# A change to a kernel

A Trainium2 kernel in Tile. Each change is traced through the code before it is run; then its result is given, and at the end why.

## The inputs

From the reference program:

~~~python
D_MODEL = 1024
BATCH = 1
SEQ = 256
DEPTH = 2
GRID_W = 64
CTX_LEN = 256
EPS = 1e-6
GLA_HEADS = 4
GLA_DK = 64
GLA_DV = 128
GLA_GATE_RANK = 16
GLA_GATE_NORM = 16.0
GLA_CHUNK = 64
MLA_HEADS = 4
MLA_NOPE = 128
MLA_ROPE = 64
MLA_V = 128
MLA_Q_RANK = 256
MLA_KV_RANK = 128
MLA_SCALE = (MLA_NOPE + MLA_ROPE) ** -0.5
ROPE_BASE = 10000.0
Q_BLOCK = 128
GLA_QK_W = GLA_HEADS * GLA_DK
GLA_V_W = GLA_HEADS * GLA_DV
MLA_V_W = MLA_HEADS * MLA_V
D_MIX = GLA_V_W + MLA_V_W
IN_PARTS = (('gla_q', GLA_QK_W), ('gla_k', GLA_QK_W), ('gla_v', GLA_V_W),
            ('gla_gf', GLA_GATE_RANK), ('gla_gb', GLA_GATE_RANK), ('gla_r', GLA_V_W),
            ('mla_cq', MLA_Q_RANK), ('mla_ckv', MLA_KV_RANK), ('mla_kr', MLA_ROPE))
D_IN = sum(w for _, w in IN_PARTS)
ALL_PARTS = tuple(n for n, _ in IN_PARTS)
CTX_STATE_PARTS = ('gla_k', 'gla_v', 'gla_gf', 'gla_gb', 'mla_ckv', 'mla_kr')
D_FF_DENSE = 2816
N_EXPERTS = 8
TOP_K = 2
D_FF_EXPERT = 3584
N_MOE = DEPTH // 2
def setup_inputs(seed: int = 0) -> dict:
    key = jax.random.key(seed)
    ks = iter(jax.random.split(key, 32))
    nrm = lambda shape, scale: jax.random.normal(next(ks), shape, jnp.float32) * scale
    gain = lambda shape: 1.0 + 0.02 * jax.random.normal(next(ks), shape, jnp.float32)
    D = D_MODEL
    return {
        'x': nrm((BATCH, SEQ, D), 1.0),
        'c': nrm((BATCH, D), 1.0),
        'ctx': nrm((BATCH, CTX_LEN, D), 1.0),
        'c_ctx': nrm((D,), 1.0),
        'w_mod': nrm((DEPTH, D, 6 * D), 0.5 * D ** -0.5),
        'b_mod': nrm((DEPTH, 6 * D), 0.02),
        'ln1_g': gain((DEPTH, D)),
        'ln2_g': gain((DEPTH, D)),
        'w_in': nrm((DEPTH, D, D_IN), D ** -0.5),
        'w_gla_g2': nrm((DEPTH, 2, GLA_GATE_RANK, GLA_QK_W), GLA_GATE_RANK ** -0.5),
        'b_gla_g2': nrm((DEPTH, 2, GLA_QK_W), 0.1),
        'gla_norm_g': gain((DEPTH, GLA_DV)),
        'mla_q_norm_g': gain((DEPTH, MLA_Q_RANK)),
        'w_uq': nrm((DEPTH, MLA_Q_RANK, MLA_HEADS * (MLA_NOPE + MLA_ROPE)), MLA_Q_RANK ** -0.5),
        'mla_kv_norm_g': gain((DEPTH, MLA_KV_RANK)),
        'w_ukv': nrm((DEPTH, MLA_KV_RANK, MLA_HEADS * (MLA_NOPE + MLA_V)), MLA_KV_RANK ** -0.5),
        'w_out': nrm((DEPTH, D_MIX, D), D_MIX ** -0.5),
        'ffn_w_gate': nrm((N_DENSE, D, D_FF_DENSE), D ** -0.5),
        'ffn_w_up': nrm((N_DENSE, D, D_FF_DENSE), D ** -0.5),
        'ffn_w_down': nrm((N_DENSE, D_FF_DENSE, D), D_FF_DENSE ** -0.5),
        'router_w': nrm((N_MOE, D, N_EXPERTS), D ** -0.5),
        'exp_w_gate': nrm((N_MOE, N_EXPERTS, D, D_FF_EXPERT), D ** -0.5),
        'exp_w_up': nrm((N_MOE, N_EXPERTS, D, D_FF_EXPERT), D ** -0.5),
        'exp_w_down': nrm((N_MOE, N_EXPERTS, D_FF_EXPERT, D), D_FF_EXPERT ** -0.5),
        'final_norm_g': gain((D,)),
    }
def setup_inputs(seed=0):
    import zlib
    import numpy as np
    out = dict(_drawn_inputs(seed))
    spreads = {}
    factors = {'ln1_g': 4.993,
     'ln2_g': 4.263,
     'b_gla_g2': 4.007,
     'gla_norm_g': 6.498,
     'mla_q_norm_g': 8.0,
     'mla_kv_norm_g': 8.0,
     'final_norm_g': 2.855}
    for name, (base, spread) in spreads.items():
        noise = np.random.default_rng([zlib.crc32(name.encode()), seed]).standard_normal(out[name].shape)
        drawn = base * np.exp(spread * noise) if base else spread * noise
        out[name] = jnp.asarray(drawn.astype(out[name].dtype))
    for name, factor in factors.items():
        out[name] = (out[name] * factor).astype(out[name].dtype)
    return out
~~~

## The kernel

This version passes the check below. Parts that the changes do not touch are left out, as marked.

~~~python
from contextlib import ExitStack
import numpy as np
import concourse.bass as bass
import concourse.tile as tile
from concourse import mybir
from concourse._compat import with_exitstack
F32 = mybir.dt.float32
F32R = mybir.dt.float32r
U8 = mybir.dt.uint8
U32 = mybir.dt.uint32
I32 = mybir.dt.int32
AF = mybir.ActivationFunctionType
ALU = mybir.AluOpType
AX = mybir.AxisListType
PSUM = bass.MemoryType.PSUM
P = 128
KD = 8
EPS = 1e-6
BS = [64, 32, 16, 8, 4, 2, 1]
NLEV = len(BS)
SCALE = 192.0 ** -0.5
FT0 = 22
PARTS = [(0, 8), (8, 8), (16, 6)]
NE = 8
NCH = 7
LOGEXP = "natural_log_exp_and_others"
(C_O32, C_ID, C_BC, C_ONE, C_S32, C_M256, C_M128, C_PERM, C_DUP, C_DUPS, C_COS, C_SIN, C_END) = (
    0, 32, 160, 672, 800, 832, 864, 896, 1024, 1152, 1280, 1536, 1792)
M_TRI, M_IOTA, M_FOLD, M_SLOT, M_END = 0, 128, 488, 496, 500
NS, MORE = 96, 1
V_BM, V_LN1, V_LN2, V_FIN, V_GLA, V_QN, V_KVN, V_C, V_END = 0, 96, 112, 128, 136, 138, 142, 144, 160
G_TM, G_KM, G_MK, G_END = 0, 1920, 2176, 2560
Q_W, K_W, E_W = 64 * NLEV, 64 * (NLEV - 1), 960
@with_exitstack
def backbone(ctx: ExitStack, tc: tile.TileContext, io, out, dbg=None, upto="all"):
    nc = tc.nc
    dbg = dbg or {}
    def dump(name, ap):
        if name in dbg:
            nc.sync.dma_start(dbg[name], ap)
    def pool(stack, name, bufs=1, **kw):
        return stack.enter_context(tc.tile_pool(name=name, bufs=bufs, reuse_waits="tile", **kw))
# ... lines 43 to 47 left out
    def bank(name, tag="pj"):
        return ps.tile([P, 512], F32, tag=tag, name=name, bufs=2)
    def log_exp_set():
        tc.keep_in_program_order(nc.scalar.preload_act_table_set(LOGEXP))
    log_exp_set()
    vec = cst.tile([P, V_END], F32, name="vec")
    nc.sync.dma_start(vec, io["vecs"])
    cf = cst.tile([P, C_END], F32, name="cf")
    nc.sync.dma_start(cf[:, :C_ID], io["cst"][:, :C_ID])
    ident = cf[:, C_ID:C_ID + P]
    one = cst.tile([P, 1], F32, name="one")
    nc.vector.memset(one, 1.0)
    eps = cst.tile([P, 1], F32, name="eps")
    nc.vector.memset(eps, EPS)
    def x_tile(name):
        return xp.tile([P, KD, 512], F32, tag="x", name=name)
    modT = [cst.tile([P, 48, 2], F32, name=f"modT{i}") for i in range(2)]
    lnneg = cst.tile([P, 40], F32, name="lnneg")
    nc.vector.tensor_scalar(lnneg, vec[:, V_LN1:V_GLA], -0.5, None, op0=ALU.mult)
    gneg = cst.tile([P, 8], F32, name="gneg")
    nc.vector.tensor_scalar(gneg, vec[:, V_GLA:V_C], -0.5, None, op0=ALU.mult)
    cs = cst.tile([P, KD, 38], F32, name="cs")
    nc.gpsimd.memset(cs, 0.0)
    sg = cst.tile([P, 16], F32, name="sg")
    def log_sigmoid(o, x):
        nc.scalar.activation(o, x, AF.Abs)
        nc.scalar.activation(o, o, AF.Exp, scale=-1.0)
        nc.scalar.activation(o, o, AF.Ln, bias=one)
        nc.vector.scalar_tensor_tensor(o, x, 0.0, o, op0=ALU.min, op1=ALU.subtract)
    cvec = vec[:, V_C:V_END]
    log_sigmoid(sg, cvec)
    nc.scalar.activation(sg, sg, AF.Exp)
    nc.vector.tensor_mul(cs[:, :, 6:8], cvec.rearrange("p (v k) -> p k v", v=2), sg.rearrange("p (v k) -> p k v", v=2))
    def mm3(o, ah, al, bh, bl, first, last):
        nc.tensor.matmul(o, ah, bh, start=first, stop=False)
        nc.tensor.matmul(o, ah, bl, start=False, stop=False)
        pe_last[:] = [nc.tensor.matmul(o, al, bh, start=False, stop=last).ins]
    def split(src, hi, lo, eng=None):
        nc.scalar.activation(hi, src, AF.Copy)
        (eng or nc.vector).tensor_sub(lo, src, hi.bitcast(F32))
    def rstd_of(ms, n, tp, tag, preload=False):
        ln = tp.tile([P, n], F32, tag="n1", name=f"ln_{tag}", bufs=1)
        if preload:
            log_exp_set()
        ins = nc.scalar.activation(ln, ms, AF.Ln, bias=eps)
        if preload:
            tc.keep_in_program_order(ins)
        y = tp.tile([P, n], F32, tag="n2", name=f"y_{tag}", bufs=1)
        moe_in["exp"] = nc.scalar.activation(y, ln, AF.Exp, scale=-0.5).ins
        a = tp.tile([P, n], F32, tag="n1", name=f"a_{tag}", bufs=1)
        nc.vector.scalar_tensor_tensor(a, ms, EPS, y, op0=ALU.add, op1=ALU.mult)
        nc.vector.tensor_mul(a, a, y)
        r = tp.tile([P, n], F32, tag="n3", name=f"r_{tag}", bufs=1)
        nc.vector.scalar_tensor_tensor(r, a, -3.0, y, op0=ALU.add, op1=ALU.mult)
        return r
    def token_sums(sq, nt, n, col, tag):
        q = n // 4
        st_ = bank(f"st_{tag}", "t0")[:, :q]
        for k in range(nt):
            s = sq(k)
            for j in range(4):
                nc.tensor.matmul(st_[32 * j:32 * j + 32], cf[:, col:col + 32], s[:, q * j:q * j + q],
                                 start=k == 0, stop=k == nt - 1)
        return st_
    def token_rs(st_, tp, tag, preload=False):
        q = st_.shape[1]
        rq = rstd_of(st_, q, tp, tag, preload)
        bc = bank(f"ms_{tag}", "t0")[:, :4 * q]
        for j in range(4):
            nc.tensor.matmul(bc[:, q * j:q * j + q], cf[:, C_BC + P * j:C_BC + P * j + P], rq, start=True, stop=True)
        return bc
    def x_sums(xT, tag, sq):
        def square(k):
            s = sq(k)
            if k % 2:
                nc.scalar.activation(s, xT[:, k], AF.Square)
            else:
                nc.vector.tensor_mul(s, xT[:, k], xT[:, k])
            return s
        return token_sums(square, KD, 512, C_O32, tag)
    def x_rs(st_, r, tp, tag, preload=False):
        nc.scalar.activation(r, token_rs(st_, tp, tag, preload), AF.Copy)
        return r
    def scales(layer, which, later=False):
        a = cst.tile([P, 8, 2], F32, tag="A", name=f"A{layer}{which}", bufs=2)
# ... lines 133 to 135 left out
        def fill_in(h):
            nc.vector.scalar_tensor_tensor(a[:, h], m[:, o + 8 + h.start:o + 8 + h.stop, :], 1.0,
                                           ln[:, h, None].to_broadcast([P, 4, 2]), op0=ALU.add, op1=ALU.mult)
# ... lines 139 to 143 left out
    def hl_tiles(name):
        hi = [hm.tile([P, 4, 512], F32R, tag="hi", name=f"{name}hi{i}", bufs=2) for i in range(2)]
        lo = [hm.tile([P, 4, 512], F32R, tag="lo", name=f"{name}lo{i}", bufs=2) for i in range(2)]
        def at(tiles):
            get = lambda k: tiles[k // 4][:, k % 4]
            get.whole = tiles
            return get
        return at(hi), at(lo)
    def modulated(xT, n, rs, a, b, hi, lo, tp, tag, ks=range(KD)):
        for k in ks:
            f = tp.tile([P, 512], F32, tag="f", name=f"f_{tag}{k}", bufs=5)
            ws = [slice(256 * s, 256 * s + 256) for s in range(n // 256)]
            if k % 2:
                nc.gpsimd.tensor_mul(f[:, :n], xT[:, k, :n], rs)
                for s, w in enumerate(ws):
                    nc.scalar.activation(f[:, w], f[:, w], AF.Identity, bias=b[:, k, s:s + 1], scale=a[:, k, s:s + 1])
                split(f[:, :n], hi(k)[:, :n], lo(k)[:, :n])
                continue
            for s, w in enumerate(ws):
                nc.vector.scalar_tensor_tensor(f[:, w], xT[:, k, w], a[:, k, s:s + 1], rs[:, w],
                                               op0=ALU.mult, op1=ALU.mult)
                nc.scalar.activation(hi(k)[:, w], f[:, w], AF.Identity, bias=b[:, k, s:s + 1])
                nc.vector.scalar_tensor_tensor(lo(k)[:, w], f[:, w], b[:, k, s:s + 1], hi(k)[:, w].bitcast(F32),
                                               op0=ALU.add, op1=ALU.subtract)
# ... lines 168 to 172 left out
    stream = pool(pre, "stream")
    def raw_tile(shape, name):
        return stream.tile(shape, F32, tag="raw", name=name, bufs=2)
    def w_split(src, n, name, eng=None, shape=None):
        hi = stream.tile([P, KD, P], F32R, tag="whi", name=f"{name}h", bufs=2)[:, :n]
        lo = stream.tile([P, KD, P], F32R, tag="wlo", name=f"{name}l", bufs=2)[:, :n]
        if shape:
            hi, lo = (v.rearrange("p (j k) c -> p j k c", **shape) for v in (hi, lo))
        split(src, hi, lo, eng)
        return hi, lo
    def mod_turn(m, chunks):
        layer, c = chunks[0]
        pm = stream.tile([P, 512], F32, tag="pm", name=f"pm{layer}_{c}", bufs=1)
        nc.scalar.activation(pm, m, AF.Copy)
        for s in range(4):
            pe_last[:] = [nc.tensor.transpose(m[:, s * P:(s + 1) * P], pm[:, s * P:(s + 1) * P], ident).ins]
        n = 2 * len(chunks)
        red = stream.tile([P, 4, 8], F32, tag="red", name=f"red{layer}_{c}", bufs=1)[:, :, :n]
        nc.vector.tensor_reduce(red, m.rearrange("p (s j r) -> p s r j", s=4, j=4)[:, :, :n, :], axis=AX.X, op=ALU.add)
        for i, (layer, c) in enumerate(chunks):
            bm = vec[:, V_BM + 48 * layer + 4 * c:V_BM + 48 * layer + 4 * c + 4]
            nc.vector.tensor_add(modT[layer][:, 4 * c:4 * c + 4, :], red[:, :, 2 * i:2 * i + 2],
                                 bm[:, :, None].to_broadcast([P, 4, 2]))
    def mod_group(chunks, src=None, tag="pj"):
        m = bank(f"mod{chunks[0][0]}_{chunks[0][1]}", tag)
        big = src is not None
        for i, (layer, c) in enumerate(chunks):
            at = 6 - 2 * i
            for h in range(2 if big else 4):
                n = 4 if big else 2
                raw = (src or stream).tile([P, n, 512], F32, tag="rm", name=f"rm{layer}_{c}_{h}", bufs=None if big else 2)
                w = io["w_mod"][layer, c]
                if big:
                    nc.sync.dma_start(raw.rearrange("p (h j) f -> p h j f", h=2),
                                      w[2 * h:2 * h + 2].rearrange("h p j f -> p h j f"))
                else:
                    nc.sync.dma_start(raw, w[h])
                for j in range(n):
                    k = n * h + j
                    g = k % 4
                    ins = nc.tensor.matmul(m[32 * g:32 * g + 32, :], cs[:, k, at:at + 32], raw[:, j, :],
                                           start=i == 0 and k < 4, stop=i == len(chunks) - 1 and k >= 4)
            pe_last[:] = [ins.ins]
            yield
        mod_turn(m, chunks)
        yield
    def mod_chunks(layer, groups, src=None):
        for g in groups:
            yield from mod_group([(layer, c) for c in g], src)
    def drain(steps):
        for _ in steps:
            pass
    xT = x_tile("x0")
    for h in range(2):
        nc.sync.dma_start(xT[:, 4 * h:4 * h + 4], io["xT"][:, 4 * h:4 * h + 4])
    nc.sync.dma_start(cf[:, C_ID:C_ONE], io["cst"][:, C_ID:C_ONE])
    rs0 = glc.tile([P, 512], F32, tag="tmr", name="rs0", bufs=1)
    boot = ExitStack()
    start = boot.enter_context(tc.tile_pool(name="start", bufs=6, side=SIDE_R, reuse_waits="tile"))
    x_rs(x_sums(xT, "l0", lambda k: start.tile([P, 512], F32, tag="sq", name=f"sq0{k}", bufs=2)), rs0, start, "l0")
    drain(mod_group([(0, 0), (0, 2)], start, "t2"))
    w_first = []
    def load_first(i):
        w_first.append(raw_tile([P, 2, KD, P], f"rw0_{2 * i}"))
        nc.sync.dma_start(w_first[i], io["w_in"][0, i].rearrange("p (j k c) -> p j k c", j=2, c=P))
    load_first(0)
    tmr = glc.tile([P, 2, E_W], F32R, tag="tmr", name="tmr", bufs=1)
    kmr = glc.tile([P, 2, P], F32R, name="kmr")
    mask = glc.tile([P, 6, 64], U8, name="mask")
    def gla_constants(tp):
        raw = tp.tile([P, G_KM], F32, tag="gcr", name="gcr", bufs=1)
        nc.sync.dma_start(raw, io["gcst"][:, G_TM:G_KM])
        nc.gpsimd.tensor_copy(tmr.rearrange("p a b -> p (a b)"), raw)
        raw = tp.tile([P, G_KM], F32, tag="gcr", name="gcr2", bufs=1)[:, :G_END - G_KM]
        nc.sync.dma_start(raw, io["gcst"][:, G_KM:])
        nc.gpsimd.tensor_copy(kmr.rearrange("p a b -> p (a b)"), raw[:, :G_MK - G_KM])
        nc.gpsimd.tensor_copy(mask.rearrange("p a b -> p (a b)"), raw[:, G_MK - G_KM:])
    def layer_mix(layer, xT, x_src, fill, end, begun=None):
        ctx_on = layer == 0
        NQ = 512 if ctx_on else 256
        with ExitStack() as ll:
            tmp = pool(ll, f"tmp{layer}")
            short = ll.enter_context(ExitStack())
            act = pool(short, f"act{layer}")
            w2 = act.tile([P, 512], F32, tag="w2", name="w2", bufs=1)
            nc.sync.dma_start(w2[64:97], io["w2"][:, layer])
            kc = act.tile([P, 512], F32, tag="kc", name="kc", bufs=1)
            cq = act.tile([P, 2, 512], F32, name="cq")
            ckv = act.tile([P, 512], F32, name="ckv")
# ... lines 262 to 266 left out
                def cut(p_, i):
                    hi, lo = w_split(w_first[p_][:, :, 4 * i:4 * i + 4], KD, f"w0_{p_}{i}", shape=dict(j=2))
                    return [(hi[:, j], lo[:, j]) for j in range(2)]
                def part(w, ts_, i, js):
                    for j in js:
                        k = 4 * i + j
                        for t in ts_:
                            hi, lo = w[t % 2 if len(w) == 2 else t]
                            mm3(oo[t], hi[:, j, :], lo[:, j, :], hhi(k), hlo(k), k == 0, k == KD - 1)
                def ordered(f, *args):
                    with tc.issue_after(pe_last[0]):
                        f(*args)
# ... lines 279 to 296 left out
                def rest():
                    part(w, range(4), 1, range(4))
                    yield from oo
# ... lines 300 to 360 left out
            if layer == 0:
                nc.sync.dma_start(cf[:, C_ONE:], io["cst"][:, C_ONE:])
                with tc.tile_pool(name="gcr", bufs=1, reuse_waits="tile") as gcr:
# ... lines 364 to 370 left out
            with ExitStack() as gl:
                g1p = pool(gl, f"gla{layer}")
                *gates, cross = gla_states(layer, g1p, tmp, kq, vt, kc, w2)
                go = g1p.tile([P, 4, NQ], F32, name=f"go{layer}")
                def latents(i):
                    o = proj(9 + i if i else 5, NQ if i else 512)
                    if i:
                        nc.scalar.activation(cq[:, i - 1, :NQ], o, AF.Copy)
                    else:
                        nc.scalar.activation(ckv, o, AF.Copy)
                        norm_kv()
                    if i == 2:
                        norm_q()
                def sq_of(src, n, tag):
                    s = tmp.tile([P, n], F32, tag="sq", name=f"sq_{tag}", bufs=2)
                    nc.scalar.activation(s, src, AF.Square)
                    return s
                def norm_kv():
                    st_ = token_sums(lambda k: sq_of(ckv, 512, f"ck{layer}"), 1, 512, C_M128, f"ck{layer}")
                    r = token_rs(st_, tmp, f"ck{layer}")
                    nc.vector.scalar_tensor_tensor(ckv, ckv, gneg[:, 6 + layer:7 + layer], r, op0=ALU.mult, op1=ALU.mult)
                def norm_q():
                    st_ = token_sums(lambda k: sq_of(cq[:, k, :NQ], NQ, f"cq{layer}{k}"), 2, NQ, C_M256, f"cq{layer}")
                    r = token_rs(st_, tmp, f"cq{layer}")
                    for k in range(2):
                        g = gneg[:, 2 + 2 * layer + k:3 + 2 * layer + k]
                        nc.vector.scalar_tensor_tensor(cq[:, k, :NQ], cq[:, k, :NQ], g, r, op0=ALU.mult, op1=ALU.mult)
                def out_gate(h):
                    o = proj(12 + h, NQ)
                    s = tmp.tile([P, NQ], F32, tag="f", name=f"sr{layer}_{h}", bufs=2)
                    log_sigmoid(s, o)
                    nc.scalar.activation(s, s, AF.Exp)
                    nc.vector.tensor_mul(go[:, h, :], o, s)
# ... lines 404 to 428 left out
            for t in range(KD):
                w_t = io["w_out"][layer, t // 2]
                if t < 2:
                    raw = stream.tile([P, 1, KD, P], F32, tag="rm", name=f"ro{layer}_{t}", bufs=2)
                    nc.sync.dma_start(raw, w_t[:, t:t + 1])
                elif t % 2 == 0:
# ... lines 435 to 438 left out
                    elif t == 4:
                        raw = glc.tile([P, 2, KD, P], F32, tag="tmr", name=f"ro{layer}_{t}", bufs=1)
# ... lines 441 to 459 left out
    def mla_queries(layer, NQ, m1, tmp, act, kc, cq):
# ... lines 461 to 465 left out
        def rope(dst, sw, tag):
            t = tmp.tile([P, 512], F32, tag="f", name=f"rp{layer}{tag}", bufs=2)[:, :256]
            nc.vector.tensor_mul(t, sw, sinT)
            nc.vector.tensor_mul(dst, dst, cosT)
            nc.vector.tensor_add(dst, dst, t)
        def whole(name):
            return tmp.tile([P, 512], F32, tag="f", name=f"{name}{layer}", bufs=2)
# ... lines 473 to 493 left out
        def queries(h):
            qn = m1.tile([P, 512], F32, tag="eq", name=f"qn{h}", bufs=2)[:, :NQ]
            o = bank(f"qn{layer}_{h}")[:, :NQ]
            for k in range(2):
                nc.tensor.matmul(o, wuq[:, k, 128 * h:128 * h + 128], cq[:, k, :NQ], start=k == 0, stop=k == 1)
            nc.scalar.activation(qn, o, AF.Copy)
            qa = m1.tile([P, 2, 512], F32R, tag="kz", name=f"qa{h}", bufs=2)[:, :, :NQ]
            o = bank(f"qa{layer}_{h}")[:, :NQ]
            nc.tensor.matmul(o, wukv[:, 0, h], qn, start=True, stop=True)
            split(o, qa[:, 0], qa[:, 1])
            return qa[:, 0], qa[:, 1]
        return kr, qr, queries, wukv
    def hi_lo(tp, hi_tag, lo_tag, n, name, lo_tp=None):
        return tuple(p_.tile([P, 512], F32R, tag=g, name=f"{name}_{g}", bufs=1)[:, :n]
                     for p_, g in ((tp, hi_tag), (lo_tp or tp, lo_tag)))
    def mla(layer, NQ, m1, tmp, ckv, mhi, mlo, kr, qr, queries, wukv):
# ... lines 510 to 519 left out
        for h in range(4):
# ... lines 521 to 524 left out
            u = tmp.tile([P, 512], F32, tag="sq", name=f"u{layer}_{h}", bufs=2)[:, :NQ]
            for grp in range(2 if ctx_on else 1):
                k0 = 0 if grp == 0 else 2
                nk = 4 - k0
                pth = m1.tile([P, 4, 256], F32R, tag="ek", name=f"pth{layer}_{h}{grp}", bufs=2)
                ptl = m1.tile([P, 4, 256], F32R, tag="qz", name=f"ptl{layer}_{h}{grp}", bufs=2)
                for qi in range(2):
# ... lines 532 to 537 left out
                    mx = tmp.tile([P, 4], F32, tag="mx", name=f"mx{layer}_{h}{q}", bufs=3)
                    nc.vector.reduce_max(mx[:, 0:1], s, axis=AX.X)
                    nc.vector.tensor_scalar(mx[:, 1:2], mx[:, 0:1], -SCALE, None, op0=ALU.mult)
                    pr = tmp.tile([P, 512], F32, tag="f", name=f"pr{layer}_{h}{q}", bufs=2)[:, :nk * P]
# ... lines 542 to 557 left out
    def gla_states(layer, g1, tmp, kq, vt, kc, w2):
        ctx_on = layer == 0
        ghi, glo = {}, {}
        for t in (2, 3, 0, 1):
            ghi[t] = g1.tile([P, 512], F32R, tag=f"gh{t}", name=f"ghi{t}", bufs=1)
            glo[t] = g1.tile([P, 512], F32R, tag=f"gl{t}", name=f"glo{t}", bufs=1)
        pst = g1.tile([P, 4, 2, 2, P], F32, name="pst")
        dps = bank(f"dps{layer}", "t2")
        for t in (2, 3, 0, 1):
# ... lines 567 to 569 left out
            a = tmp.tile([P, 512], F32, tag="sq", name=f"ga{layer}_{t}", bufs=2)
# ... lines 571 to 579 left out
            kt = tmp.tile([P, 512], F32, tag="f", name=f"kt{layer}_{t}", bufs=2)
# ... lines 581 to 595 left out
        dsum = tmp.tile([P, 512], F32, tag="sq", name=f"ds{layer}", bufs=2)
# ... lines 597 to 600 left out
        dec = g1.tile([P, 4, 4], F32, name="dec")
        nc.scalar.activation(dec, dtr.rearrange("p (c t r) -> p c t r", c=4, t=4)[:, :, :, 0], AF.Exp)
        S = {(3, 0): pst[:, 2, :, 0], (2, 1): pst[:, 3, :, 1]}
        for d, t, frm in ((0, 0, 3), (1, 1, 2), (0, 1, 0), (1, 0, 1)):
            src = S[frm, d]
            S[t, d] = dst = g1.tile([P, 2, P], F32, name=f"S{t}{d}")
# ... lines 607 to 609 left out
        cross = [g1.tile([P, P], F32, name=f"cross{hh}") for hh in range(2)]
# ... lines 611 to 613 left out
    def gla_tile(layer, t, g1, tmp, kq, vt, S, ghi, glo, cross):
        ts_ = slice(t * P, t * P + P)
        o = bank(f"o{layer}_{t}", "t2")
        ss = g1.tile([P, 4], F32, tag="ss", name=f"ss{layer}_{t}", bufs=2)
        for p_ in range(2):
            tag = f"{layer}_{t}{p_}"
            q, k = kq[:, 1, p_, ts_], kq[:, 0, p_, ts_]
            eq = g1.tile([P, 2, Q_W], F32, tag="eq", name=f"eq{tag}", bufs=2)
            ek = g1.tile([P, 2, 512], F32, tag="ek", name=f"ek{tag}", bufs=2)
            qz = g1.tile([P, 8, P], F32, tag="qz", name=f"qz{tag}", bufs=2)
            kz = g1.tile([P, 8, P], F32, tag="kz", name=f"kz{tag}", bufs=2)
# ... lines 625 to 641 left out
            for hh in range(2):
# ... lines 643 to 646 left out
                for slot, lv in enumerate((7, 0, 1, 2, 3, 4, 5, 6)):
                    ks = k if lv > 5 else kz[:, lv]
                    for i in range(2):
                        nc.tensor.matmul(w[halves[i], slot], ks[r, halves[i]], qz[r, lv, halves[1 - i if lv == 0 else i]],
                                         start=True, stop=True)
                at = g1.tile([P, 64], F32, tag="at", name=f"at{tag}{hh}", bufs=4)
                nc.scalar.activation(at, w[:, 0], AF.Copy)
                for i in range(2):
                    nc.scalar.activation(cross[hh][halves[i], halves[1 - i]], w[halves[i], 1], AF.Copy)
                for lv in range(1, NLEV):
                    nc.vector.copy_predicated(at, mask[:, lv - 1], w[:, lv + 1])
                oo = o[:, h * P:h * P + P]
                first = True
                for d in range(2):
                    if (t, d) in S:
# ... lines 662 to 664 left out
                for i in range(2):
                    nc.tensor.matmul(oo[halves[i]], at[halves[i]], vt[halves[i], t, h * P:h * P + P], start=False, stop=True)
                junk = tmp.tile([P, P], F32, tag="jk", name=f"jk{tag}{hh}", bufs=1)
                nc.scalar.activation(junk, oo, AF.Square, scale=128.0 ** -0.5, accum_out=ss[:, h:h + 1])
        rs = rstd_of(ss, 4, g1, f"o{layer}_{t}")
        on = tmp.tile([P, 512], F32, tag="sq", name=f"on{layer}_{t}", bufs=2)
        nc.vector.tensor_mul(on.rearrange("p (h v) -> p h v", h=4), o.rearrange("p (h v) -> p h v", h=4),
                             rs[:, :, None].to_broadcast([P, 4, P]))
        def done(go, mhi, mlo):
            tr = bank(f"tr{layer}_{t}", "t2")
            for h in range(4):
                nc.tensor.transpose(tr[:, h * P:h * P + P], on[:, h * P:h * P + P], ident)
            g = go[:, :, ts_]
            nc.vector.scalar_tensor_tensor(g, tr.rearrange("p (h t) -> p h t", h=4), gneg[:, layer:layer + 1], g,
                                           op0=ALU.mult, op1=ALU.mult)
            split(g, mhi.whole[0][:, :, ts_], mlo.whole[0][:, :, ts_], nc.gpsimd)
        return done
    def ffn(xT):
        with ExitStack() as ll:
            fm = ll.enter_context(tc.tile_pool(name="fm", bufs=4, reuse_waits="tile"))
            a2, sh2, g2 = scales(0, 1)
            hhi, hlo = hl_tiles("f")
            with ExitStack() as nl:
                md = pool(nl, "mdf", side=SIDE_R)
                st_ = x_sums(xT, "f", lambda k: md.tile([P, 512], F32, tag="sq", name=f"sqf{k}", bufs=8))
                rs = x_rs(st_, md.tile([P, 512], F32, name="rsf"), md, "f")
                modulated(xT, 512, rs, a2, sh2, hhi, hlo, md, "f")
            fp = pool(ll, "ffn")
            tmp = pool(ll, "ftmp")
            drain(mod_group([(0, 10), (0, 11), (1, 0), (1, 1)], fm))
            steps = mod_chunks(1, ((2, 3, 4, 5), (6, 7, 10, 11)), fm)
            for k0, nk in PARTS:
                ghi = fp.tile([P, KD, 512], F32R, tag="ghi", name=f"ghi{k0}")
                glo = fp.tile([P, KD, 512], F32R, tag="glo", name=f"glo{k0}")
                for t in range(nk):
                    raw = raw_tile([P, 2, KD, P], f"rg{k0 + t}")
                    nc.sync.dma_start(raw, io["w_gu"][k0 + t])
                    oo = []
                    for i in range(2):
                        hi, lo = w_split(raw[:, i], KD, f"g{k0 + t}{i}")
                        o = bank(f"gu{k0 + t}{i}", f"t{i}")
# ... lines 706 to 708 left out
                    s = tmp.tile([P, 512], F32, tag="f", name=f"sg{k0 + t}", bufs=2)
# ... lines 710 to 712 left out
                    next(steps, None)
                for t in range(KD):
                    if t % 2 == 0:
                        raw = raw_tile([P, 2, KD, P], f"rd{k0}_{t}")
                        nc.sync.dma_start(raw[:, :, :nk], io["w_d"][t // 2][:, :, k0:k0 + nk])
                    hi, lo = w_split(raw[:, t % 2, :nk], nk, f"d{k0}_{t}")
                    y = bank(f"yd{k0}_{t}", "t2")
                    for k in range(nk):
                        mm3(y, hi[:, k, :], lo[:, k, :], ghi[:, k, :], glo[:, k, :], k == 0, k == nk - 1)
                    for s in range(2):
                        w = slice(256 * s, 256 * s + 256)
                        nc.vector.scalar_tensor_tensor(xT[:, t, w], y[:, w], g2[:, t, s:s + 1], xT[:, t, w],
                                                       op0=ALU.mult, op1=ALU.add)
            sq = [hm.tile([P, 4, 512], F32, tag="lo", name=f"sq1{i}", bufs=2) for i in range(2)]
            log_exp_set()
            rs = x_rs(x_sums(xT, "l1", lambda k: sq[k // 4][:, k % 4]), glc.tile([P, 512], F32, name="rs1"), tmp, "l1")
            drain(mod_group([(1, 8), (1, 9)], fm, "t1"))
        dump("x1", xT)
        return rs
    def open_moe():
        a2, sh2, g2 = scales(1, 1)
        tok = pool(right, "tok", side=SIDE_R)
        raws = right.enter_context(ExitStack())
        mraw.extend((raws.enter_context(tc.tile_pool(name="mraw", bufs=8, side=SIDE_R, reuse_waits="tile")), raws))
        x = tok.tile([P, 2, 1024], F32, name="xtok")
        mc = tok.tile([P, M_END], F32, name="mc")
        nc.sync.dma_start(mc, io["mcst"])
        wr = tok.tile([P, KD, 32], F32, name="wr")
        nc.sync.dma_start(wr, io["w_r"])
        wsh = tok.tile([P, KD, NE], F32, name="wsh")
        nc.vector.tensor_mul(wsh, wr[:, :, :NE], sh2[:, :, 0:1].to_broadcast([P, KD, NE]))
        csum = tok.tile([P, NE], F32, name="csum")
        nc.vector.tensor_reduce(csum, wsh.rearrange("p k e -> p e k"), axis=AX.X, op=ALU.add)
        nc.vector.tensor_mul(wr, wr, a2[:, :, 0:1].to_broadcast([P, KD, 32]))
        lc = bank("lc", "t2")
        nc.tensor.matmul(lc[:, :NE], cf[:, C_ONE:C_ONE + P], csum, start=True, stop=True)
        lconst = tok.tile([P, NE], F32, name="lconst")
        nc.vector.tensor_copy(lconst, lc[:, :NE])
        lg = bank("lg", "t2")
        ss = tok.tile([P, 2, 5], F32, name="ss")
        moe_in.update(x=x, mc=mc, lg=lg, lconst=lconst, ss=ss, a2=a2, sh2=sh2, g2=g2)
        tb = {}
        def squares(part, src):
            junk = bank(f"junk{part}", "t2").rearrange("p (t c) -> p t c", t=2)
            for t in range(2):
                nc.scalar.activation(junk[:, t, :src.shape[2]], src[:, t], AF.Square, scale=1.0 / 32,
                                     accum_out=ss[:, t, part:part + 1])
        def each(xT, k):
            j = k % 4
            nc.tensor.matmul(lg[32 * j:32 * j + 32, :256], wr[:, k, :], xT[:, k, :256], start=k < 4, stop=k >= 4)
            solo = k >= 6
            kk = 0 if solo else k % 2
            if not kk:
                tb[0] = bank(f"tb{k}", f"t{(k if solo else k // 2) % 2}")
            o = tb[0].rearrange("p (t c) -> p t c", t=2)
            for t in range(2):
                nc.tensor.transpose(o[:, t, kk * P:kk * P + P], xT[:, k, t * P:t * P + P], ident)
            if solo or kk:
                k0 = k - kk
                w = slice(k0 * P, k * P + P)
                if solo:
                    squares(k - 3, o[:, :, :P])
                    nc.vector.tensor_copy(x[:, :, w], o[:, :, :P])
                else:
                    nc.scalar.activation(x[:, :, w], o, AF.Copy)
                    squares(k // 2, x[:, :, w])
        return each
    def moe(xT):
        mr = mraw[0]
        with ExitStack() as ll:
# ... lines 783 to 786 left out
            def token_rstd(i, s, tag, **kw):
                ms = tmp.tile([P, 2], F32, tag="ms", name=f"ms_{tag}", bufs=2)[:, :i]
                nc.vector.tensor_reduce(ms, s, axis=AX.X, op=ALU.add)
                return rstd_of(ms, i, tmp, tag, **kw)
            rs = token_rstd(2, ss, "m")
            rooted = moe_in["exp"]
            lgq = mp.tile([P, 256], F32, name="lgq")
# ... lines 794 to 797 left out
            lgs = mp.tile([P, 2, 8], F32, name="lgs")
# ... lines 799 to 802 left out
            tx = xp.tile([P, 2, 2, 1024], F32R, tag="x", name="tx")
# ... lines 804 to 806 left out
            mx = mp.tile([P, 2, 8], F32, name="mx")
            ix = mp.tile([P, 2, 8], U32, name="ix")
# ... lines 809 to 811 left out
            fx = mp.tile([P, 2, 2], F32, name="fx")
            nc.vector.tensor_copy(fx, ix[:, :, 0:2])
            oh = mp.tile([P, 2, 2, 8], F32, name="oh")
            nc.vector.tensor_tensor(oh, mc[:, None, None, M_IOTA:M_IOTA + 8].to_broadcast([P, 2, 2, 8]),
                                    fx[:, :, :, None].to_broadcast([P, 2, 2, 8]), op=ALU.is_equal)
            msel = mp.tile([P, 2, 8], F32, name="msel")
# ... lines 818 to 822 left out
            pos = mp.tile([P, 2, 8], F32, name="pos")
# ... lines 824 to 839 left out
            def load(src, name, home=None):
                if home is None:
                    home = free[rot[0] % len(free)]
                    rot[0] += 1
                tp, tag, bufs = home
                raw = tp.tile([P, 2048], F32, tag=tag, name=name, bufs=bufs)
                nc.sync.dma_start(raw, src)
                return raw
            def zeroed(shape, name, tp, dt=F32, **kw):
                z = tp.tile(shape, dt, name=name, **kw)
                (nc.vector if tp is ps else nc.gpsimd).memset(z.bitcast(F32), 0.0)
                return z
            G, U = (bank(n) for n in "GU")
            T, Tt = (bank(n, "t0") for n in ("T", "Tt"))
            Y, Y3 = (bank(n, "t1") for n in ("Y", "Y3"))
            back = zp.tile([P, 4, 256], F32R, name="back")
            yf = zeroed([P, 2, 512], "yf", zp)
            yhi, ylo = (zp.tile([P, 2, 512], F32R, name=n) for n in ("yhi", "ylo"))
            def select(e):
                sel = xsp.tile([P, 2, 2, NS], F32R, tag="sel", name=f"sel{e}", bufs=2)
                for i in range(2):
                    for t in range(2):
                        nc.vector.tensor_scalar(sel[:, t, i, :], iota, pos[:, t, e + i:e + i + 1], None, op0=ALU.is_equal)
                return sel
            def gather_pair(e, xs):
                sel = select(e)
                for k in range(KD):
                    o = bank(f"gx{e}_{k}", "t2")[:, :2 * NS]
                    for i, src in enumerate((thi, tlo)):
                        for t in range(2):
                            nc.tensor.matmul(o, src[:, t, k * P:k * P + P], sel[:, t].rearrange("p i s -> p (i s)"),
                                             start=i + t == 0, stop=i + t == 2)
                    nc.scalar.activation(xs[:, k].rearrange("p i s -> p (i s)"), o, AF.Identity, bias=sh2[:, k, 0:1],
                                         scale=a2[:, k, 0:1])
            def tokens_of(e):
                return xsp.tile([P, KD, 2, NS], F32, tag="xs", name=f"xs{e}", bufs=2)
            wts = mp.tile([P, 4, 2], F32, name="wts")
            comb = mp.tile([P, 2, 8], F32, name="comb")
            def weigh():
                nc.vector.tensor_sub(wts[:, 0], mx[:, :, 1], mx[:, :, 0])
                nc.scalar.activation(wts[:, 0], wts[:, 0], AF.Exp)
                nc.vector.tensor_scalar(wts[:, 1], wts[:, 0], 1.0, None, op0=ALU.add)
                nc.vector.reciprocal(wts[:, 2], wts[:, 1])
                nc.vector.tensor_mul(wts[:, 3], wts[:, 0], wts[:, 2])
                for t in range(2):
                    nc.vector.tensor_scalar(comb[:, t, :], oh[:, t, 0, :], wts[:, 2, t:t + 1], None, op0=ALU.mult)
                    nc.vector.scalar_tensor_tensor(comb[:, t, :], oh[:, t, 1, :], wts[:, 3, t:t + 1], comb[:, t, :],
                                                   op0=ALU.mult, op1=ALU.add)
            head = {}
            def weights_of(e, at, homes=(None, None)):
                return [head.pop((e, n, at), None) or load(io[n][e, at], f"{n}{e}_{at}", h)
                        for n, h in zip(("w_eg", "w_eu"), homes)]
            def early(e, at, homes=(None, None)):
                head.update({(e, n, at): r for n, r in zip(("w_eg", "w_eu"), weights_of(e, at, homes))})
# ... lines 894 to 902 left out
            cmax = mp.tile([P, 1], F32, name="cmax")
            nc.vector.reduce_max(cmax, count[:, :NE], axis=AX.X)
            cint = mp.tile([P, 1], I32, name="cint")
            nc.vector.tensor_copy(cint, cmax)
            over = mp.tile([P, NE], F32, name="over")
            nc.vector.tensor_scalar(over, count[:, :NE], 64.5, None, op0=ALU.is_gt)
            oint = mp.tile([P, NE], I32, name="oint")
            nc.vector.tensor_copy(oint, over)
            large = [nc.values_load(oint[0:1, e:e + 1], min_val=0, max_val=1) for e in range(NE)]
            where = zp.tile([P, NE, 256], F32, name="where")
            g2row, g2rest = (mp.tile([P, 512 // (1 + i)], F32, name=f"g2row{i}") for i in range(2))
            def lay_out():
# ... lines 915 to 920 left out
                for part, (n, dst) in enumerate(((2, g2row), (4, g2rest))):
                    o = bank(f"g2r{part}", "t2")
                    m = P // n
                    for k in range(KD):
                        dg = mp.tile([P, P], F32, tag="dg", name=f"dg{part}{k}", bufs=2)
# ... lines 926 to 930 left out
            def send_back(e):
                for q in range(4):
                    nc.vector.tensor_scalar(back[:, q], where[:, e], mc[:, M_SLOT + q:M_SLOT + q + 1], None,
                                            op0=ALU.is_equal)
            def outcome(big):
                for dh in range(2):
                    rows, rest = slice(64 * dh, 64 * dh + 64), slice(64 - 64 * dh, 128 - 64 * dh)
                    nc.vector.tensor_mul(yf[rows, dh], Y[rows], g2row[rows])
                    if big:
                        for v in range(2):
                            r = slice(rest.start + 32 * v, rest.start + 32 * v + 32)
                            nc.vector.tensor_mul(yf[r, dh, 256 * v:256 * v + 256], Y3[r, :256], g2rest[r])
                    else:
                        nc.gpsimd.memset(yf[rest, dh], 0.0)
                split(yf, yhi, ylo)
            def scatter(e):
                for dh in range(2):
                    for t in range(2):
                        o = bank(f"sc{e}_{dh}{t}", "t2")
                        for q in range(2):
                            w = slice(256 * q, 256 * q + 256)
                            for n, v in enumerate((yhi, ylo)):
                                nc.tensor.matmul(o[:, w], back[:, 2 * dh + q, t * P:t * P + P], v[:, dh, w],
                                                 start=n == 0, stop=n == 1)
                        w = slice(512 * dh, 512 * dh + 512)
                        nc.vector.scalar_tensor_tensor(x[:, t, w], o, comb[:, t, e:e + 1], x[:, t, w],
                                                       op0=ALU.mult, op1=ALU.add)
            def width(p):
                return 512 if p < 3 else 256
            def gate_up(e, p, xs, kt, raws, main, rest, step):
                i, N, nk = e % 2, width(p), 2 if p < 3 else 4
                raws = [r.rearrange("p (k h f) -> p k h f", k=nk, h=2) for r in raws]
# ... lines 963 to 978 left out
            def gated(e, p, big):
                N = width(p)
                s = mp.tile([P, 512], F32, tag="s", name=f"s{e}{p}{big}", bufs=2)[:, :N]
                tc.keep_in_program_order(nc.scalar.activation(s, G[:, :N], AF.Silu))
                nc.vector.tensor_mul(s, U[:, :N], s)
                s3 = None
                if big:
                    s3 = mp.tile([P, 512], F32, tag="s3", name=f"s3{e}{p}", bufs=2)[:, :N]
                    nc.scalar.activation(s3, T[:, :N], AF.Copy)
                return s, s3
            def turn(e, p, hid, big):
                N = width(p)
# ... lines 991 to 994 left out
                ht = mp.tile([P, 512], F32, tag="ht", name=f"ht{e}{p}{big}", bufs=2)[:, :N]
                nc.scalar.activation(ht, tr, AF.Copy)
                h3 = None
                if big:
# ... lines 999 to 1001 left out
                    h3 = mp.tile([P, 4, 2, 32], F32, tag="h3", name=f"h3{e}{p}", bufs=2)[:, :N // P]
                    sg3 = mp.tile([P, 4, 2, 32], F32, tag="sg3", name=f"sg3{e}{p}", bufs=1)[:, :N // P]
# ... lines 1004 to 1047 left out
            def soon(e):
                return tc.switch_hint({mybir.EngineType.PE: large[e]}, 2, f"size{e}")
# ... lines 1050 to 1085 left out
            lnrow = hm.tile([P, 1024], F32, tag="hi", name="lnrow", bufs=2)
# ... lines 1087 to 1092 left out
            fs = mp.tile([P, 2, 2], F32, name="fs")
            for n in range(2):
                for t in range(2):
                    junk = mp.tile([P, 512], F32, tag="sg", name=f"junk{n}{t}", bufs=2)
                    nc.scalar.activation(junk, x[:, t, 512 * n:512 * n + 512], AF.Square, scale=1.0 / 32,
                                         accum_out=fs[:, t, n:n + 1])
            res = hm.tile([P, 2, 1024], F32, tag="lo", name="res", bufs=2)
# ... lines 1100 to 1119 left out
    spill = dram.tile([P, KD, 256], F32, name="spill")
# ... lines 1121 to 1128 left out
def overflow(tc, nc, first, v):
    mc, pos, comb, x, thi, tlo, io, mr = (v[n] for n in ("mc", "pos", "comb", "x", "thi", "tlo", "io", "mr"))
    a2, sh2, g2, ident, ones, bank, mm3, split = (
        v[n] for n in ("a2", "sh2", "g2", "ident", "ones", "ps_bank", "mm3", "split"))
    one_up = M_IOTA + 1 + first
    with tc.tile_pool(name=f"ov{first}", bufs=1, reuse_waits="tile") as op, tc.For_i(0, NE, 1) as ev:
        pc = op.tile([P, 4], F32, name="pc")
# ... lines 1136 to 1138 left out
        sel = op.tile([P, 2, P], F32R, name="ovsel")
        sel_t = op.tile([P, 256], F32R, name="ovselT")
        w_slot = op.tile([P, 1], F32, name="ovw")
# ... lines 1142 to 1149 left out
        xhi = op.tile([P, KD, P], F32R, name="ovxhi")
        xlo = op.tile([P, KD, P], F32R, name="ovxlo")
        for k in range(KD):
# ... lines 1153 to 1156 left out
            f = op.tile([P, 512], F32, tag="sg", name=f"ovgf{k}", bufs=2)[:, :P]
# ... lines 1158 to 1160 left out
        def cut(src, name):
            hi = op.tile([P, 1024], F32R, tag="ehi", name=f"{name}h", bufs=2)
            lo = op.tile([P, 1024], F32R, tag="elo", name=f"{name}l", bufs=2)
            split(src, *(w.rearrange("p (k c) -> p k c", c=src.shape[2]) for w in (hi, lo)))
            return hi, lo
        def weights(n, at, width=None):
            src = io[n][bass.ds(ev, 1), at].rearrange("o p c -> p (o c)")
            if width is None:
                return src
            return src.rearrange("p (k h f) -> p k h f", k=2, h=2)[:, :, width]
        y = [bank(f"ovy{n}") for n in range(2)]
        for c in range(NCH):
            oo = []
            for i, n in enumerate(("w_eg", "w_eu")):
                o = bank(f"oveg{c}{i}", f"t{i}")
                for half in range(2):
                    raw = op.tile([P, 4, 512], F32, tag="raw", name=f"ovr{c}{i}{half}", bufs=3)
# ... lines 1178 to 1189 left out
            s = op.tile([P, 512], F32, tag="sg", name=f"ovs{c}", bufs=2)
# ... lines 1191 to 1195 left out
            hh = op.tile([P, 512], F32R, tag="hh", name=f"ovhh{c}", bufs=2)
            hl = op.tile([P, 512], F32R, tag="hl", name=f"ovhl{c}", bufs=2)
            split(tr, hh, hl)
            for half in range(2):
                raw = op.tile([P, 2, 1024], F32, tag="raw", name=f"ovd{c}{half}", bufs=3)
# ... lines 1201 to 1208 left out
        g2row = op.tile([P, 2, 512], F32, name="ovg2")
        for n in range(2):
            o = bank(f"ovg{n}", "t2")
            for q in range(4):
                dg = op.tile([P, P], F32, tag="dg", name=f"ovdg{n}{q}", bufs=2)
# ... lines 1214 to 1216 left out
        for n in range(2):
            f = op.tile([P, 512], F32, tag="sg", name=f"ovyf{n}", bufs=2)
            nc.vector.scalar_tensor_tensor(f, y[n], w_slot, g2row[:, n], op0=ALU.mult, op1=ALU.mult)
            yh = op.tile([P, 512], F32R, tag="hh", name=f"ovyh{n}", bufs=2)
            yl = op.tile([P, 512], F32R, tag="hl", name=f"ovyl{n}", bufs=2)
# ... lines 1222 to 1228 left out
SIDE_R = "right"
def constants():
# ... lines 1231 to 1276 left out
    return {"cst": c, "mcst": np.ascontiguousarray(m.astype(f)), "gcst": np.ascontiguousarray(g.astype(f))}
def layout(x, c, ctx, c_ctx, w_mod, b_mod, ln1_g, ln2_g, w_in, w_gla_g2, b_gla_g2, gla_norm_g,
           mla_q_norm_g, w_uq, mla_kv_norm_g, w_ukv, w_out, ffn_w_gate, ffn_w_up, ffn_w_down,
           router_w, exp_w_gate, exp_w_up, exp_w_down, final_norm_g):
# ... lines 1281 to 1320 left out
def build(arrays, dbg_shapes=None, upto="all"):
    import concourse.bacc as _bacc
    nc = _bacc.Bacc("TRN2", target_bir_lowering=False, num_devices=1)
    io = {n: nc.dram_tensor(f"in_{n}", v.shape, mybir.dt.from_np(v.dtype), kind="ExternalInput").ap()
          for n, v in arrays.items()}
    out = nc.dram_tensor("out_0", (P, 2, 1024), F32, kind="ExternalOutput").ap()
    dbg = {n: nc.dram_tensor(f"dbg_{n}", s, F32, kind="ExternalOutput").ap() for n, s in (dbg_shapes or {}).items()}
    with tile.TileContext(nc) as tc:
        backbone(tc, io, out, dbg, upto)
    return nc
def kernel(**inputs):
    from concourse.bass_utils import run_bass_kernel_spmd as _run
    arrays = layout(**{k: np.asarray(v) for k, v in inputs.items()})
    nc = build(arrays)
    r = _run(nc, [{f"in_{n}": v for n, v in arrays.items()}], core_ids=[0])
    o = r.results[0]["out_0"]
    return np.ascontiguousarray(o.transpose(1, 0, 2).reshape(1, 256, 1024))
~~~

## The check

Each version is built for the chip and then run in the instruction-level simulator with its race detector on. The run must end, and the outputs must be finite and agree with the reference within bounds. A version can fail by a data race, a semaphore race, a deadlock, NaN or inf, wrong values, a read of memory that it has not written, or a refusal by the build. The simulator fills memory that was never written with NaN and refuses most reads of bytes that still belong to an earlier tile. Tile gives a tile its slot at its first write; tiles of one tag take their slots in the order in which the code first writes them, while other ready work may be reordered; a deadlock over slots is found when the kernel is built. The race detector takes semaphore waits and drains, with what follows from them, as order. Queue order serves between TensorE's matmuls and transposes, except in the row-tile case below; on another engine it does not order a compute instruction's write after an earlier compute instruction's read, whatever the distance. It also counts as data races, when nothing orders them, two engines on one PSUM bank and 32-partition quadrant, reads included; two matmuls from different row tiles of one tiling mode into one bank and quadrant; and two Pool instructions in which different Q7 cores both read or both write the same 16 partitions, the cores being counted from each operand's start partition. A wait on an engine's compute instruction covers its earlier compute instructions. Most reads of SBUF or PSUM bytes last written under another tensor's name are refused, padding included.

## Change 1, to the kernel above

~~~diff
--- before.py
+++ after.py
@@ -216,6 +216,40 @@
             yield
         mod_turn(m, chunks)
         yield
+    def mod_sums(groups, src, tp):
+        for items in groups:
+            sums = {}
+            for layer, c in dict.fromkeys(i[:2] for i in items):
+                vs = [v for l_, c_, v in items if (l_, c_) == (layer, c)]
+                for h in range(2):
+                    raw = src.tile([P, 4, 512], F32, tag="rm", name=f"rm{layer}_{c}_{h}", bufs=None)
+                    nc.sync.dma_start(raw.rearrange("p (h j) f -> p h j f", h=2),
+                                      io["w_mod"][layer, c, 2 * h:2 * h + 2].rearrange("h p j f -> p h j f"))
+                    for j in range(4):
+                        k = 4 * h + j
+                        for v in vs:
+                            by = cs[:, k, 6 + v:7 + v]
+                            if k == 0:
+                                sums[layer, c, v] = tp.tile([P, 512], F32, tag="msum", name=f"ms{layer}_{c}_{v}", bufs=4)
+                            o = sums[layer, c, v]
+                            if k == 0:
+                                nc.vector.tensor_scalar(o, raw[:, j, :], by, None, op0=ALU.mult)
+                            else:
+                                nc.vector.scalar_tensor_tensor(o, raw[:, j, :], by, o, op0=ALU.mult, op1=ALU.add)
+                        yield
+            layer, c, _ = items[0]
+            m = bank(f"mod{layer}_{c}")
+            for g, i in enumerate(items):
+                nc.tensor.matmul(m[32 * g:32 * g + 32, :], cf[:, C_ONE:C_ONE + 32], sums[i], start=True, stop=True)
+            pm = stream.tile([P, 512], F32, tag="pm", name=f"pm{layer}_{c}", bufs=1)
+            nc.scalar.activation(pm, m, AF.Copy)
+            for s in range(4):
+                nc.tensor.transpose(m[:, s * P:(s + 1) * P], pm[:, s * P:(s + 1) * P], ident)
+            turned = m.rearrange("p (s g r) -> p g s r", s=4, g=4)
+            for g, (layer, c, v) in enumerate(items):
+                b = V_BM + 48 * layer + 4 * c
+                nc.vector.tensor_add(modT[layer][:, 4 * c:4 * c + 4, v], turned[:, g, :, 0], vec[:, b:b + 4])
+            yield
     def mod_chunks(layer, groups, src=None):
         for g in groups:
             yield from mod_group([(layer, c) for c in g], src)
@@ -691,8 +725,11 @@
                 modulated(xT, 512, rs, a2, sh2, hhi, hlo, md, "f")
             fp = pool(ll, "ffn")
             tmp = pool(ll, "ftmp")
-            drain(mod_group([(0, 10), (0, 11), (1, 0), (1, 1)], fm))
-            steps = mod_chunks(1, ((2, 3, 4, 5), (6, 7, 10, 11)), fm)
+            both = [[(layer, c + i, v) for i in range(2) for v in range(2)] for layer, c in ((0, 10), (1, 0), (1, 2))]
+            steps = mod_sums(both + [[(1, c + i, 0) for i in range(4)] for c in (4, 8)], fm, tmp)
+            def step(n):
+                for _ in range(n):
+                    next(steps, None)
             for k0, nk in PARTS:
                 ghi = fp.tile([P, KD, 512], F32R, tag="ghi", name=f"ghi{k0}")
                 glo = fp.tile([P, KD, 512], F32R, tag="glo", name=f"glo{k0}")
@@ -702,6 +739,7 @@
                     oo = []
                     for i in range(2):
                         hi, lo = w_split(raw[:, i], KD, f"g{k0 + t}{i}")
+                        step(2)
                         o = bank(f"gu{k0 + t}{i}", f"t{i}")
                         for k in range(KD):
                             mm3(o, hi[:, k, :], lo[:, k, :], hhi(k), hlo(k), k == 0, k == KD - 1)
@@ -710,12 +748,12 @@
                     nc.scalar.activation(s, oo[0], AF.Silu)
                     nc.vector.tensor_mul(s, oo[1], s)
                     split(s, ghi[:, t, :], glo[:, t, :])
-                    next(steps, None)
                 for t in range(KD):
                     if t % 2 == 0:
                         raw = raw_tile([P, 2, KD, P], f"rd{k0}_{t}")
                         nc.sync.dma_start(raw[:, :, :nk], io["w_d"][t // 2][:, :, k0:k0 + nk])
                     hi, lo = w_split(raw[:, t % 2, :nk], nk, f"d{k0}_{t}")
+                    step(2)
                     y = bank(f"yd{k0}_{t}", "t2")
                     for k in range(nk):
                         mm3(y, hi[:, k, :], lo[:, k, :], ghi[:, k, :], glo[:, k, :], k == 0, k == nk - 1)
@@ -726,7 +764,7 @@
             sq = [hm.tile([P, 4, 512], F32, tag="lo", name=f"sq1{i}", bufs=2) for i in range(2)]
             log_exp_set()
             rs = x_rs(x_sums(xT, "l1", lambda k: sq[k // 4][:, k % 4]), glc.tile([P, 512], F32, name="rs1"), tmp, "l1")
-            drain(mod_group([(1, 8), (1, 9)], fm, "t1"))
+            drain(steps)
         dump("x1", xT)
         return rs
     def open_moe():
~~~

### Trace

1. Inventory of the diff.
 - Hunk 1 adds `mod_sums`. It uses `rm` tiles from `src`, four `msum` tiles from `tp`, VectorE multiply-adds over `cs[:, k, 6 + v]`, and one `pj` bank. It also uses `stream` tag `pm`, four transposes, and writes to `modT[layer][:, 4c:4c+4, v]`.
 - Hunk 2 replaces the drained `mod_group` and `mod_chunks` in `ffn` by one generator. It has three groups with both `v` and two groups with `v` = 0 only. It also adds `step(n)`.
 - Hunks 3 and 4 put `step(2)` after each weight split, in gate/up and in down, and remove `next(steps, None)`.
 - Hunk 5 replaces the drained group (1,8),(1,9) on tag `t1` by `drain(steps)`.

2. Arithmetic of one sum. The old stationary slice `cs[:, k, at:at + 32]` with `at = 6` puts column 6 in output row 0 and column 7 in row 1. The new scalar `cs[:, k, 6 + v:7 + v]` is the same number. For h = 0, j = 0, k is 0 and `tensor_scalar` writes the whole `o`. For h = 0, j = 1 the accumulation reads `o`. The last trip is h = 1, j = 3, k = 7. The DMA takes `w_mod[layer, c, 2h:2h+2]` with the same rearrangement as `w[2 * h:2 * h + 2]`. All eight k are covered once.

3. Partition sum. `cf[:, C_ONE:C_ONE + 32]` is the start of the 128 columns that `lc` uses to sum `csum`. The bytes are loaded by `nc.sync.dma_start(cf[:, C_ONE:], ...)` in layer 0, before `ffn`. The `constants` body is left out, but `lconst` needs a plain sum there, and `overflow` takes a view called `ones`. Shapes are K = 128, M = 32, N = 512, so the output fills one 2 KiB bank in quadrant g.

4. Do the four `start=True` matmuls clear each other? The Trainium skill's PSUM page limits the clear to the bank times the written quadrants. Each item has its own quadrant and a single matmul, so nothing partial is lost. All four use the full 128 rows, so they differ in column tile only, not in row tile.

5. Turn. `pm` takes all 128 rows of `m`, all written because each group has exactly four items: 2 × 2, or 4 × 1. The transpose gives `m[p, 128s + 32g + r] = pm[32g + r, 128s + p]`. Then `turned[:, g, :, 0]` is [P, 4] over s, which is item g's column 128s + p, the place `modT[..., 4c + s, v]` expects. The add has one PSUM input and one SBUF input, which is legal. Row 32g holds item g's sum. The ScalarE read, the transposes and the VectorE reads touch one tile, so Tile puts waits between them.

6. Slots. `msum` has `bufs=4`, and a group holds four sums until its matmuls. The fifth sum, first of group 1, waits for a matmul of group 0, which comes earlier in the code. `rm` keeps four 8 KiB slots (`bufs=None` takes the pool's 4). The fifth load waits for VectorE work on the first tile, and that work needs only `cs`, the tile and a `msum` slot. Tag `pj` has no other user among the printed lines of `ffn`. No slot waits on a later instruction, so no cycle appears. `ftmp` grows by 4 × 2 KiB = 8 KiB; the full total cannot be formed from the lines printed.

7. Is the gate ready in time? Yields are 17 + 17 + 17 + 33 + 33 = 117. The first part has nk = 8, two splits each, two steps each: 32 yields. Group 0, with (0,10) and (0,11), ends at the 17th yield, in t = 4. The first read of `g2[:, t, s:s + 1]` is in down at t = 0, after 32 yields. Both v of layer 0 are written before it. The 117th yield comes in the third part's gate/up at t = 5, and `drain(steps)` then finds nothing left to add.

8. Does the dropped `pe_last` update matter? `mod_sums` does not set it, but every `mm3` in down does, so it names an earlier real TensorE instruction. `issue_after` adds only an ordering edge to it. No data depends on that value.

9. Coverage of `modT[1]`. Before, layer 1's chunks 0 to 11 each got both columns, through `modT[layer][:, 4 * c:4 * c + 4, :]`. Now chunks 0 to 3 get v = 0 and v = 1. Chunks 4 to 11 come from `[(1, c + i, 0) for i in range(4)] for c in (4, 8)` and get v = 0 only. So `modT[1][:, 16:48, 1]` has no writer. `modT` is allocated with `cst.tile([P, 48, 2], ...)` and no printed line clears it.

10. Who reads the missing column? For layer 1's first norm, the scale section is 8:16, from chunks 2 and 3, both written. For the second norm, `open_moe` calls `scales(1, 1)`. Its `fill_in` executes `scalar_tensor_tensor(a[:, h], m[:, o + 8 + h.start:o + 8 + h.stop, :], 1.0, ...)` against a [P, 4, 2] broadcast. The trailing `:` takes both columns. The line setting `o` is left out. The six sections of eight put the second norm's scale at 32:40, written by chunks 8 and 9. Layer 0 and the old drained (1,8),(1,9) before `open_moe` agree with that.

11. Could the read be narrower? The printed operand width is 2 and the output `a[:, h]` is also [P, 4, 2]. Chunks 8 and 9 for v = 1 are in no group, so on every schedule this VectorE instruction reads eight never-written words per partition. Later uses take `a2[:, k, 0:1]`, `sh2[:, k, 0:1]` and `a2[:, :, 0:1]`, so the final output would not depend on them. The read itself still happens, and it returns the simulator's NaN fill, which also lands in `a[:, :, 1]`.

12. Weighing. Sums, turn, quadrants, slots and step timing all close. The one fault is certain: `fill_in` for layer 1, second norm, reads column v = 1 of chunks 8 and 9, which nothing writes. The forecast is a read of never-written memory in `scales(1, 1)`. The nearest alternative is that the same event is reported as a NaN on the way, and a smaller chance remains that the unused column is tolerated.

Verdict before the run: it reads memory that it has not written, or goes out of bounds (chance of passing: 10 in 100).

### Result

The version read memory that it had not written, or went out of bounds.

~~~text
RuntimeError: Attempt to read data for sbuf tensor modT1_79 (id: 11) accessed memory that's partially uninitialized
~~~

## Trying a fix

Steps 9 and 10 found it: `modT1_79` is `modT[1]`, partially uninitialized in `[:, 16:48, 1]`, which the two-column `fill_in` reads. The repair defines that column once at allocation, covering chunks 4 to 11, and keeps the single-column groups.

~~~diff
--- before.py
+++ after.py
@@ -63,4 +63,5 @@
         return xp.tile([P, KD, 512], F32, tag="x", name=name)
     modT = [cst.tile([P, 48, 2], F32, name=f"modT{i}") for i in range(2)]
+    nc.gpsimd.memset(modT[1][:, 16:, 1:2], 0.0)
     lnneg = cst.tile([P, 40], F32, name="lnneg")
     nc.vector.tensor_scalar(lnneg, vec[:, V_LN1:V_GLA], -0.5, None, op0=ALU.mult)
~~~

The zeros give `fill_in` a finite unused column, `(0 + 1) * ln`; the printed uses take column 0. The memset covers 32 words per partition that no `tensor_add` writes, and adds no tile or space. The remaining risk is a fault hidden behind the first: wrong values from the new sums, since the contents of `C_ONE` are not printed, or a race in the turn. Both look unlikely. Chance of passing: 88 in 100.

The patched version passed the check.

The run confirms that defining the column is enough; the patched version was not run on a chip. The patch removes the uninitialized read and gives up no part of the change, though `fill_in` still computes an unused column. By the printed uses no value that is used changes, so the patch only quiets the check. For layer 1's second norm alone, narrowing that read to column 0 was another possible place (not run). That `fill_in` is the reader, stated as fact, rests on left-out lines that set `m` and `o`. By step 10 it would read only `[:, 32:40, 1]`, not all of `[:, 16:48, 1]` as the sentence before the run has it.

## Why change 1 failed

The rule, a refused read of unwritten memory, comes from the check. Before the change `mod_turn` protected the reader: it wrote `4 * c:4 * c + 4, :` from `red`, both columns for every chunk. By the code the reading operation is elementwise, so stale bytes on a chip would stay in the unused column: likely only the checker objects (not run).

The trace in hindsight. The forecast was right, and by the real cause. Step 9 decided it by listing which chunks lose `v` = 1; step 10 found the likely reader.

Step 11 has one false count: "this VectorE instruction reads eight never-written words per partition". Each `fill_in` operand is `[P, 4, 2]`, so one instruction reads four unwritten words; eight is the total over two halves. Its last sentence is also false for this run: the read did not return the NaN fill into `a[:, :, 1]`, because the simulator refused it.

The 117 yields in step 7 recount correctly (17 + 17 + 17 + 33 + 33).

Step 10's section 32:40 rests on the left-out line that sets `o`, and step 3 on the unseen body of `constants`. Step 12 therefore says too much in calling the read by `fill_in` certain: the message names the tensor, not the reader. The result settles the doubt in step 12 about a tolerated unused column: it is refused. The pass of the patched version supports the sums, the slots and the space that step 6 could not total.

To carry over. When a change stops computing columns that no final result needs, list every reader of the tile and check its operand width: a read of the full width still touches the unwritten column, even if the result there is discarded.
